# A change to a kernel

A Trainium2 kernel in raw Bass. Each change is traced through the code before it is run; then its result is given, and at the end why.

## The inputs

From the reference program:

~~~python
D_MODEL = 1024
BATCH = 1
SEQ = 512
DEPTH = 1
N_MIXERS = 2
EPS = 1e-6
DSW_PATTERNS = ((128, 1), (512, 4), (2048, 16))
DSW_GROUPS = len(DSW_PATTERNS)
DSW_HEADS = 16
DSW_HEAD_DIM = D_MODEL // DSW_HEADS
DSW_IN_DIM = 3 * DSW_GROUPS * DSW_HEADS * DSW_HEAD_DIM
GLA_HEADS = 4
GLA_DK = D_MODEL // 2
GLA_DV = D_MODEL
GLA_HK = GLA_DK // GLA_HEADS
GLA_HV = GLA_DV // GLA_HEADS
GLA_GATE_RANK = 16
GLA_TAU = 16.0
GLA_CHUNK = 64
GLA_SPLITS = (GLA_DK, 2 * GLA_DK, 2 * GLA_DK + GLA_DV, 2 * GLA_DK + GLA_DV + GLA_GATE_RANK)
GLA_IN_DIM = 2 * GLA_DK + 2 * GLA_DV + GLA_GATE_RANK
FFN_DIM = 2816
CONV_WIDTH = 3
N_ATTN_LAYERS = (DEPTH + 1) // N_MIXERS
N_GLA_LAYERS = DEPTH // N_MIXERS
kernel_name = "hybrid_dilated_attn_gla_convffn_adaln"
_drawn_inputs = setup_inputs
def setup_inputs(seed: int = 0) -> dict:
    key = jax.random.key(seed)
    ks = jax.random.split(key, 20)
    D, F = D_MODEL, FFN_DIM
    def nrm(k, shape, scale):
        return jax.random.normal(k, shape, jnp.float32) * scale
    return {
        "x": nrm(ks[0], (BATCH, SEQ, D), 1.0),
        "c": nrm(ks[1], (BATCH, D), 1.0),
        "w_ada": nrm(ks[2], (DEPTH, D, 6 * D), 0.5 * D ** -0.5),
        "b_ada": nrm(ks[3], (DEPTH, 6 * D), 0.01),
        "norm_mix": 1.0 + nrm(ks[4], (DEPTH, D), 0.01),
        "norm_ffn": 1.0 + nrm(ks[5], (DEPTH, D), 0.01),
        "attn_w_in": nrm(ks[6], (N_ATTN_LAYERS, D, DSW_IN_DIM), D ** -0.5),
        "attn_w_out": nrm(ks[7], (N_ATTN_LAYERS, D, D), D ** -0.5),
        "gla_w_in": nrm(ks[8], (N_GLA_LAYERS, D, GLA_IN_DIM), D ** -0.5),
        "gla_w_gate": nrm(ks[9], (N_GLA_LAYERS, GLA_GATE_RANK, GLA_DK), GLA_GATE_RANK ** -0.5),
        "gla_b_gate": nrm(ks[10], (N_GLA_LAYERS, GLA_DK), 0.01),
        "gla_norm": 1.0 + nrm(ks[11], (N_GLA_LAYERS, GLA_HV), 0.01),
        "gla_w_out": nrm(ks[12], (N_GLA_LAYERS, GLA_DV, D), GLA_DV ** -0.5),
        "ffn_w_up": nrm(ks[13], (DEPTH, D, 2 * F), D ** -0.5),
        "ffn_conv_w": nrm(ks[14], (DEPTH, CONV_WIDTH, F), CONV_WIDTH ** -0.5),
        "ffn_conv_b": nrm(ks[15], (DEPTH, F), 0.01),
        "ffn_w_down": nrm(ks[16], (DEPTH, F, D), F ** -0.5),
        "norm_final": 1.0 + nrm(ks[17], (D,), 0.01),
    }
def setup_inputs(seed=0):
    import zlib
    import numpy as np
    out = dict(_drawn_inputs(seed))
    spreads = {}
    factors = {'b_ada': 6.331, 'norm_mix': 8.0, 'norm_ffn': 8.0, 'ffn_conv_b': 8.0, 'norm_final': 5.746}
    for name, (base, spread) in spreads.items():
        noise = np.random.default_rng([zlib.crc32(name.encode()), seed]).standard_normal(out[name].shape)
        drawn = base * np.exp(spread * noise) if base else spread * noise
        out[name] = __import__('jax').numpy.asarray(drawn.astype(out[name].dtype))
    for name, factor in factors.items():
        out[name] = (out[name] * factor).astype(out[name].dtype)
    return out
~~~

## The kernel

This version passes the check below. Parts that the changes do not touch are left out, as marked.

~~~python
from contextlib import ExitStack
import concourse.bass as bass
from concourse import mybir
F32 = mybir.dt.float32
F32R = mybir.dt.float32r
ACT = mybir.ActivationFunctionType
ALU = mybir.AluOpType
AX = mybir.AxisListType
P = 128
T = 512
D = 1024
KT = D // P
NT = T // P
H, E = 16, 64
PAIRS = H // 2
GROUPS = 3
FF = 2816
FT = FF // P
HALF = T // 2
QUAD = 32
EPS = 1e-6
SCORE_SCALE = float(E) ** -0.5
MASKED = -3.0e38
ROOT_STEPS = 6
MIX_STEPS = 8
STRIPS = 3 * GROUPS
RING = 3
QKV_STRIPS = PAIRS * STRIPS
OUT_STRIPS = KT
FRAW, FRING = 2, 4
# ... lines 31 to 39 stand in the diff
    if s < GROUPS:
        return "v", s
# ... lines 42 to 49 left out
def decoder_layer(nc, x, c, w_ada, b_ada, norm_mix, norm_ffn, attn_w_in, attn_w_out,
                  ffn_w_up, ffn_conv_w, ffn_conv_b, ffn_w_down, norm_final, out):
    x_rows = x[0].rearrange("(i p) d -> i p d", p=P)
    out_rows = out[0].rearrange("(i p) d -> i p d", p=P)
# ... lines 54 to 60 left out
    with ctx:
        def tensor(scope, name, shape, dt=F32):
            return scope.enter_context(nc.sbuf_tensor(name, shape, dt))
        def sem(name):
            return ctx.enter_context(nc.semaphore(name))
        xT = tensor(ctx, "xT", [P, KT, T])
        raw = tensor(ctx, "raw", [P, RING, KT, P])
        wh = tensor(ctx, "wh", [P, FRING, KT, P], F32R)
        wl = tensor(ctx, "wl", [P, FRING, KT, P], F32R)
        ident = tensor(ctx, "ident", [P, P])
# ... lines 71 to 74 left out
        mod_raw = tensor(ctx, "mod_raw", [P, MOD])
        mod = tensor(ctx, "mod", [P, MOD])
        gain = tensor(ctx, "gain", [P, 2, KT])
# ... lines 78 to 84 left out
        root = tensor(ctx, "root", [P, ROOT_STEPS + 1, 3 * NT])
        ssq_o = tensor(ctx, "ssq_o", [P, NT, 2])
# ... lines 87 to 96 left out
        oh = tensor(scope_a, "oh", [P, PAIRS, T], F32R)
        ol = tensor(scope_a, "ol", [P, PAIRS, T], F32R)
        hh = tensor(scope_a, "hh", [P, KT, T], F32R)
# ... lines 100 to 106 stand in the diff
        xr = tensor(scope_s, "xr", [P, KT, T])
        rows_a = tensor(scope_s, "rows_a", [ROWS_A, P])
        rows_b = tensor(scope_s, "rows_b", [ROWS_B, P])
        xn = tensor(scope_s, "xn", [P, 2, T])
        same = tensor(scope_s, "same", [4, P])
        scope_s.close()
        scope_f = ExitStack()
# ... lines 114 to 120 stand in the diff
        act_l = tensor(scope_f, "act_l", [P, FT, T], F32R)
        gate_in = tensor(scope_f, "gate_in", [P, T])
        gate = tensor(scope_f, "gate", [P, T])
# ... lines 124 to 130 left out
        out_n = tensor(scope_e, "out_n", [P, NT, D])
        nfin = tensor(scope_e, "nfin", [P, D])
        scope_e.close()
        banks = [ctx.enter_context(nc.psum_tensor(f"bank{i}", [P, T], F32)) for i in range(8)]
        proj, score, turn, o_acc = banks[0:2], banks[2:4], banks[4:6], banks[6:8]
# ... lines 136 to 138 left out
        ada1_in = [sem(f"ada1_in{i}") for i in range(KT)]
        raw_in = [sem(f"raw_in{i}") for i in range(RING)]
        ada_in = sem("ada_in")
        const_done = sem("const_done")
        cond_step, mod_step = sem("cond_step"), sem("mod_step")
        acc1_step, weighted, pool_acc1_step = sem("acc1_step"), sem("weighted"), sem("pool_acc1_step")
        start_turned = sem("start_turned")
        start_taken = sem("start_taken")
# ... lines 147 to 152 stand in the diff
        mod1_done, mod1_taken = sem("mod1_done"), sem("mod1_taken")
        same_done = sem("same_done")
        h_ready, l_ready = sem("h_ready"), sem("l_ready")
        strip_done, strip_taken = sem("strip_done"), sem("strip_taken")
        tail_done = sem("tail_done")
        acc_step = sem("acc_step")
        y_done = sem("y_done")
# ... lines 160 to 163 left out
        scaled, pv_done = sem("scaled"), sem("pv_done")
        oa_copied, o_summed, oh_done, ol_done = sem("oa_copied"), sem("o_summed"), sem("oh_done"), sem("ol_done")
        x1_done = sem("x1_done")
        scores_seen, strip_seen = sem("scores_seen"), sem("strip_seen")
        fraw_in = [sem(f"fraw_in{i}") for i in range(FRAW)]
# ... lines 169 to 176 stand in the diff
        SCORE_AT = {0: 0, 2: 1, 4: 2, 6: 3}
        TURN_V_AT = {3: 0, 5: 1, 7: 2}
# ... lines 179 to 181 left out
        PV_AT = {14: 0, 15: 1, 16: 2, 17: 3}
        HALVES = 2 * STRIPS
# ... lines 184 to 197 stand in the diff
            return isinstance(n, int) and n == PAIRS - 1
        def qkv_bank(n, par, s):
# ... lines 200 to 206 left out
                return h // 2 + 3 if h < 6 else None
            return h // 2 + 2
# ... lines 209 to 215 stand in the diff
            return slice(at, at + n) if isinstance(at, int) else bass.ds(at, n)
        def bodies(eng, body):
# ... lines 218 to 223 left out
        def p_blocks(j):
            tiles = (2 * (j % 2), 2 * (j % 2) + 1)
            return [(b, part) for b in tiles for part in range(2) if not (j == 0 and b == 0 and part == 0)]
        def tile_of(t, f):
            at = slice(f, f + 1) if isinstance(f, int) else bass.ds(f, 1)
# ... lines 229 to 267 left out
        def _(sp):
            sp.dma_start(cond[:, 0, :], c_cols).then_inc(c_in, 16)
# ... lines 270 to 287 stand in the diff
                    at = {"q": 0, "k": 1, "v": 2}[kind] * GROUPS * D + g * D
                    src = w_qkv[:, :, columns(sp, at + P * n, P)]
# ... lines 290 to 318 left out
            with sp.Fori(1, FT) as f:
                for u in range(2):
                    src = up_columns(f, u)
# ... lines 322 to 324 left out
            with sp.Fori(0, FT // 2) as m:
                for u in range(2):
                    j = UP_STRIPS + 2 * m + u
                    src = w_down[columns(sp, 2 * m + u, 1)].rearrange("a p n -> p (a n)")
                    sp.wait_ge(fh_ready, j - FRAW + 1)
                    sp.wait_ge(fl_ready, j - FRAW + 1)
                    sp.dma_start(raw[:, u].rearrange("p t n -> p (t n)"), src).then_inc(fraw_in[u], 16)
            sp.wait_ge(act_l_done, FT)
# ... lines 333 to 341 stand in the diff
            nc.gpsimd.memset(ones[:], 1.0).then_inc(const_done, 1)
            nc.gpsimd.memset(mask[:], 0.0).then_inc(const_done, 1)
# ... lines 344 to 351 left out
            for r in range(4):
                if r:
                    pool.wait_ge(const_done, 6 + 2 * r)
                part = mask[QUAD * r:QUAD * (r + 1), 0]
# ... lines 356 to 359 left out
            pool.wait_ge(const_done, 14)
            for g in range(2):
# ... lines 362 to 367 stand in the diff
                if t >= 2:
# ... lines 369 to 374 stand in the diff
            for i in range(NT):
                pe.wait_ge(x_in[i], 16)
# ... lines 377 to 381 left out
                last.then_inc(start_turned, 1)
            pe.wait_ge(rows_in, 5 * 16)
# ... lines 384 to 390 stand in the diff
                    last = nc.tensor.transpose(banks[t % 4][:, P * i:P * (i + 1)], xr_nat[:, i, P * t:P * (t + 1)], ident[:])
                last.then_inc(start_turned, 1)
            def start_modulation(c):
                lo, hi = ADA1[c]
# ... lines 395 to 404 stand in the diff
                for s, t in [(s, t) for t in tiles for s in range(RING)]:
                    if t == 0:
                        pe.wait_ge(l_ready, s + 1)
                    if s == 0:
                        pe.wait_ge(hl_done, t + 1)
                    bank = qkv_bank(0, 0, s)
                    if t == 0:
                        pe.wait_ge(start_taken, 2 * KT + 2)
                    nc.tensor.matmul(bank[:], wl[:, s, t], hh[:, t], start=(t == 0), stop=False)
                    nc.tensor.matmul(bank[:], wh[:, s, t], hh[:, t], start=False, stop=False)
# ... lines 415 to 426 stand in the diff
                    nc.tensor.matmul(bank[:], wh[:, slot, t], xh[:, t], start=False, stop=False)
                    last = nc.tensor.matmul(bank[:], wh[:, slot, t], xl[:, t], start=False, stop=(t == KT - 1))
                return last
            def make_scores(n, par, d):
# ... lines 431 to 433 left out
                side, tiles = d // 2, (2 * (d % 2), 2 * (d % 2) + 1)
                for b in tiles:
                    at = HALF * (b % 2)
                    if side == 0:
                        lo = P * max(b - 1, 0)
# ... lines 439 to 556 left out
            for hf in range(2):
                tokens = slice(HALF * hf, HALF * (hf + 1))
# ... lines 559 to 566 left out
                        spread_root(0)
            pe.wait_ge(fl_ready, 2)
# ... lines 569 to 577 stand in the diff
                        nc.tensor.matmul(banks[j][:, tokens], wl_first[:, j, t], fh[:, t, tokens], start=(t == 0), stop=False)
                        nc.tensor.matmul(banks[j][:, tokens], wh_first[:, j, t], fh[:, t, tokens], start=False, stop=False)
# ... lines 580 to 583 left out
            def up(i):
                for w in range(2):
                    for u in range(2):
# ... lines 587 to 593 left out
                        bank, slot = banks[2 * w + u], 2 * w + u
# ... lines 595 to 598 left out
                        last.then_inc(fstrip_done, 1)
            up(0)
            with pe.Fori(1, FT // 2) as i:
# ... lines 602 to 632 stand in the diff
            act.dma_start(rows_a[0:MOD], b_ada[0].rearrange("(r p) -> r p", p=P)).then_inc(rows_in, 16)
            act.dma_start(rows_a[MOD:MOD + KT], norm_mix[0].rearrange("(r p) -> r p", p=P)).then_inc(rows_in, 16)
            act.dma_start(rows_a[MOD + KT:ROWS_A], norm_ffn[0].rearrange("(r p) -> r p", p=P)).then_inc(rows_in, 16)
            act.dma_start(rows_b[0:3 * FT], ffn_conv_w[0].rearrange("k (r p) -> (k r) p", p=P)).then_inc(rows_in, 16)
            act.dma_start(rows_b[3 * FT:ROWS_B], ffn_conv_b[0].rearrange("(r p) -> r p", p=P)).then_inc(rows_in, 16)
# ... lines 638 to 645 left out
            def root_of(q, lo, hi):
                act.wait_ge(norm_step, ROOT_STEPS * q + 1)
                nc.scalar.activation(root[:, 2, lo:hi], root[:, 1, lo:hi], ACT.Sqrt).then_inc(root_done, 1)
# ... lines 649 to 658 left out
            def split_h(sem_in, value, src, dst, free, done):
# ... lines 660 to 662 left out
                nc.scalar.activation(dst, src, ACT.Copy).then_inc(done, 1)
            def split_qkv(n, s):
                g = STRIPS * n + s
                free = None if isinstance(g, int) and g <= RING else (strip_done, g - RING + 1)
                slot = qkv_slot(n, s)
# ... lines 668 to 686 stand in the diff
            def body(n, par, project, attend):
# ... lines 688 to 734 left out
            def square(e):
                o, tokens = X1_STEPS[e]
                act.wait_ge(x1_done, e + 1)
                if e >= 3:
                    act.wait_ge(sq_added, e - 2)
                nc.scalar.activation(sq2[:, e % 2, tokens] if e else sq_sum[:], xT[:, o, tokens], ACT.Square
                                     ).then_inc(sq_done, 1)
# ... lines 742 to 749 stand in the diff
            for e in range(4, 8):
                square(e)
                if e == 5:
# ... lines 753 to 765 stand in the diff
            split_slot(split_h, 2, 2, 32, fh_ready, wh)
# ... lines 767 to 775 left out
            def up(i):
                for w in range(2):
                    f = 2 * i + w
                    for u in range(2):
# ... lines 780 to 783 left out
                        if u == 1:
                            act.wait_ge(fstrip_done, j)
                            nc.scalar.activation(gate_in[:], banks[2 * w][:], ACT.Identity, bias=tap(3, f),
                                                 scale=tap(2, f)).then_inc(tap2_done, 1)
# ... lines 788 to 791 left out
            def down(k, u, pair):
                if not (isinstance(k, int) and k >= FT - 3):
# ... lines 794 to 805 stand in the diff
            nc.vector.tensor_scalar(cond[:, 2], cond[:, 1], 1.0, None, ALU.add).then_inc(cond_step, 1)
            dve.wait_ge(cond_step, 2)
            nc.vector.reciprocal(cond[:, 3], cond[:, 2]).then_inc(cond_step, 1)
            dve.wait_ge(cond_step, 3)
            nc.vector.tensor_tensor(cond[:, 4], cond[:, 0], cond[:, 3], ALU.mult).then_inc(cond_step, 1)
            dve.wait_ge(cond_step, 4)
            def accumulate(c):
# ... lines 813 to 827 stand in the diff
                tokens = X1_STEPS[e][1]
# ... lines 829 to 833 left out
            def inverse_root(q, sums, lo, hi):
                v, y, r = root[:, 1, lo:hi], root[:, 3, lo:hi], root[:, ROOT_STEPS, lo:hi]
                nc.vector.tensor_scalar(v, sums, 1.0 / D, EPS, ALU.mult, ALU.add).then_inc(norm_step, 1)
                dve.wait_ge(root_done, q + 1)
                nc.vector.reciprocal(y, root[:, 2, lo:hi]).then_inc(norm_step, 1)
                dve.wait_ge(norm_step, ROOT_STEPS * q + 2)
                nc.vector.tensor_tensor(root[:, 4, lo:hi], y, y, ALU.mult).then_inc(norm_step, 1)
                dve.wait_ge(norm_step, ROOT_STEPS * q + 3)
                nc.vector.tensor_tensor(root[:, 5, lo:hi], root[:, 4, lo:hi], v, ALU.mult).then_inc(norm_step, 1)
                dve.wait_ge(norm_step, ROOT_STEPS * q + 4)
                nc.vector.tensor_scalar(root[:, 0, lo:hi], root[:, 5, lo:hi], -0.5, 1.5, ALU.mult, ALU.add
                                        ).then_inc(norm_step, 1)
                dve.wait_ge(norm_step, ROOT_STEPS * q + 5)
                nc.vector.tensor_tensor(r, y, root[:, 0, lo:hi], ALU.mult).then_inc(norm_step, 1)
# ... lines 848 to 854 stand in the diff
            dve.wait_ge(const_done, 16)
            nc.vector.tensor_scalar(xn[:, 0, 0:P], banks[7][:, 0:P], 1.0, -MASKED, ALU.subtract, ALU.mult
                                    ).then_inc(same_done, 1)
            dve.wait_ge(same_done, 2)
            nc.vector.tensor_tensor(mask[:, 1, P:HALF], mask[:, 1, P:HALF], xn[:, 0, 0:P], ALU.min).then_inc(same_done, 1)
# ... lines 860 to 863 left out
            def split_qkv(n, s):
                split_l(h_ready, STRIPS * n + s + 1, raw[:, s % RING], wh[:, qkv_slot(n, s)],
                        wl[:, qkv_slot(n, s)], l_ready)
            dve.sem_inc(masked, 1)
            dve.sem_inc(o_summed, 1)
# ... lines 869 to 880 stand in the diff
                                        ).then_inc(mod_step, 1)
                dve.wait_ge(mod_step, 2 * c + 1)
                nc.vector.scalar_tensor_tensor(gain[:, 0, lo:hi], mod[:, KT + lo:KT + hi], 1.0,
                                               cols_a[:, MOD + lo:MOD + hi], ALU.add, ALU.mult).then_inc(mod_step, 1)
                dve.wait_ge(mod_step, 2 * (c + 1))
            def start_tiles(c):
                for t in range(*ADA1[c]):
                    dve.wait_ge(start_taken, KT + 2 + t + 1)
                    if t >= 2:
                        dve.wait_ge(hl_done, t - 1)
                    nc.vector.tensor_scalar(xn[:, t % 2], xr[:, t], gain[:, 0, t:t + 1], mod[:, t:t + 1],
                                            ALU.mult, ALU.add).then_inc(xn_done, 1)
                    dve.wait_ge(xn_done, t + 1)
                    dve.wait_ge(hh_done, t + 1)
# ... lines 895 to 909 stand in the diff
            def mask_scores(n, d):
# ... lines 911 to 913 left out
                for b in (2 * (d % 2), 2 * (d % 2) + 1):
                    lo = P if d == 0 and b == 0 else 0
# ... lines 916 to 932 left out
            def body(n, par, project, attend):
# ... lines 934 to 998 left out
                if attend:
# ... lines 1000 to 1005 left out
                    at = bass.ds(n - 1, 1)
                    nc.vector.tensor_tensor(ol[:, at].rearrange("p a n -> p (a n)"), o_sum[:],
                                            oh[:, at].rearrange("p a n -> p (a n)").bitcast(F32),
                                            ALU.subtract).then_inc(ol_done, 1)
            bodies(dve, body)
# ... lines 1011 to 1020 stand in the diff
                    dve.wait_ge(strip_done, QKV_STRIPS + o + 1)
                else:
                    dve.wait_ge(tail_done, e - OUT_AHEAD + 1)
                nc.vector.scalar_tensor_tensor(xT[:, o, tokens], out_banks[o % 4][:, tokens],
                                               mod[:, 2 * KT + o:2 * KT + o + 1], xT[:, o, tokens],
                                               ALU.mult, ALU.add).then_inc(x1_done, 1)
                if e not in (0, 1, 8):
                    add_square(e - 1)
            def second_root(hf):
                lo = NT + 2 * hf
                dve.wait_ge(sq_summed, hf + 1)
                inverse_root(1 + hf, squares[:, 2 * hf:2 * hf + 2], lo, lo + 2)
                for i in (2 * hf, 2 * hf + 1):
                    nc.vector.tensor_scalar(diag[:, P * i:P * (i + 1)], ident[:], root[:, ROOT_STEPS, NT + i:NT + i + 1],
# ... lines 1035 to 1053 stand in the diff
            for e in range(4, 8):
                add_attention(e)
                if e == 5:
                    split_first(split_l, 0, fl_ready, wl)
# ... lines 1058 to 1076 stand in the diff
                dve.wait_ge(fstrip_done, 2 * f + 2)
                nc.vector.tensor_tensor(gate[:], gate[:], banks[2 * w + 1][:], ALU.mult).then_inc(gated, 1)
                dve.wait_ge(act_h_done, f + 1)
                nc.vector.tensor_tensor(tile_of(act_l, f), gate[:], tile_of(act_h, f).bitcast(F32),
                                        ALU.subtract).then_inc(act_l_done, 1)
# ... lines 1082 to 1097 left out
            gate_branch(FT - 1, 1)
            def down(k, u, pair):
# ... lines 1100 to 1119 stand in the diff
    import numpy as np
    import concourse.bacc as bacc
# ... lines 1122 to 1133 left out
~~~

## The check

Each version is built for the chip and then run in the instruction-level simulator with its race detector on. The run must end, and the outputs must be finite and agree with the reference within bounds. A version can fail by a data race, a semaphore race, a deadlock, NaN or inf, wrong values, a read of memory that it has not written, or a refusal by the build. The simulator fills memory that was never written with NaN and refuses most reads of bytes that still belong to an earlier tile.

## Change 1, to the kernel above

~~~diff
--- before.py
+++ after.py
@@ -31,9 +31,9 @@
 UP_STRIPS = 2 * FT
 PT_RING = 4
 MOD = 6 * KT
+MIDDLE = (2, 6)
 MOD1 = 2 * KT
-HALF_D = D // 2
-ADA1 = ((0, 4), (4, 6), (6, 8))
+ADA1 = ((0, 2), (2, 4), (4, 6), (6, 8))
 ROWS_A = MOD + 2 * KT
 ROWS_B = 4 * FT
 def strip_of(s):
@@ -100,7 +100,7 @@
         hl = tensor(scope_a, "hl", [P, KT, T], F32R)
         scope_a.close()
         scope_s = ExitStack()
-        ada1 = tensor(scope_s, "ada1", [P, KT, 2 * HALF_D])
+        ada1 = tensor(scope_s, "ada1", [P, 2, KT, D // 2])
         acc1 = tensor(scope_s, "acc1", [P, MOD1 * P])
         x_nat = tensor(scope_s, "x_nat", [P, NT, D])
         xr_nat = tensor(scope_s, "xr_nat", [P, NT, D])
@@ -114,7 +114,8 @@
         sq2 = tensor(scope_f, "sq2", [P, 2, T])
         sq_sum = tensor(scope_f, "sq_sum", [P, T])
         diag = tensor(scope_f, "diag", [P, T])
-        xn2 = tensor(scope_f, "xn2", [P, 2, T])
+        xn2 = tensor(scope_f, "xn2", [P, 2, HALF])
+        xs2 = tensor(scope_f, "xs2", [P, 2, HALF])
         fh = tensor(scope_f, "fh", [P, KT, T], F32R)
         fl = tensor(scope_f, "fl", [P, KT, T], F32R)
         act_h = tensor(scope_f, "act_h", [P, FT, T], F32R)
@@ -147,6 +148,7 @@
         sq_done, sq_summed, sq_added = sem("sq_done"), sem("sq_summed"), sem("sq_added")
         row_squares = sem("row_squares")
         norm_step, root_done = sem("norm_step"), sem("root_done")
+        pool_xr_done, shifted = sem("pool_xr_done"), sem("shifted")
         xr_done, diag_done, spread_done = sem("xr_done"), sem("diag_done"), sem("spread_done")
         xn_done = sem("xn_done")
         hh_done, hl_done = sem("hh_done"), sem("hl_done")
@@ -169,8 +171,10 @@
         fh_ready, fl_ready, fstrip_done = sem("fh_ready"), sem("fl_ready"), sem("fstrip_done")
         tap2_done, tap1_done, tap0_done = sem("tap2_done"), sem("tap1_done"), sem("tap0_done")
         gate_done, gated, act_h_done, act_l_done = sem("gate_done"), sem("gated"), sem("act_h_done"), sem("act_l_done")
-        x2_done, nat_done, ssq_done, rstd_step, out_done, stored = (
-            sem("x2_done"), sem("nat_done"), sem("ssq_done"), sem("rstd_step"), sem("out_done"), sem("stored"))
+        x2_done, nat_done, ssq_done, rstd_step, out_done, root_o_done, stored = (
+            sem("x2_done"), sem("nat_done"), sem("ssq_done"), sem("rstd_step"), sem("out_done"),
+            sem("root_o_done"), sem("stored"))
+        gained, out_a_done = sem("gained"), sem("out_a_done")
         block = ctx.enter_context(nc.Block())
         def turns_before(n):
             return 0 if isinstance(n, int) and n == 0 else 6 * n - 4
@@ -184,14 +188,19 @@
         TURN_V_FIRST = {6: 0, 7: 1, 8: 2}
         ADA_READ_FIRST = {4: 0, 5: 1, 6: 2, 7: 3, 12: 4, 13: 5, 14: 6, 15: 7}
         ADA_FIRST = 17
-        FILL_AT = {1: 3, 3: 3, 5: 3, 7: 11, 12: 1, 14: 1, 15: 1, 16: 1, 17: 4}
+        FILL_AT = {1: 3, 3: 3, 5: 3, 7: 10, 12: 3, 14: 1, 15: 1, 17: 4}
         OUT_AHEAD = 4
         out_banks = banks[0:OUT_AHEAD]
         fill_steps = [(o, t) for o in range(OUT_AHEAD) for t in range(KT - 1)]
         X1_STEPS = ([(o, slice(0, T)) for o in range(OUT_AHEAD)] +
                     [(o, slice(HALF * hf, HALF * (hf + 1))) for hf in range(2) for o in range(OUT_AHEAD, OUT_STRIPS)])
-        def start_bank(c, g):
-            return banks[(5 + g, 7, 4)[c]]
+        def start_bank(c):
+            return banks[(5, 6, 7, 4)[c]]
+        BACK_AT = {4: (0,), 5: (1,), 6: (2, 3), 7: (4, 5, 6, 7)}
+        def out_part(t, m):
+            return t[:, m % 4, T * (m // 4):T * (m // 4 + 1)]
+        def y_bank(o):
+            return banks[(o + 4) % 8]
         def is_first(n):
             return isinstance(n, int) and n == 0
         def is_last(n):
@@ -209,7 +218,7 @@
         def out_slot(o):
             return {2: 3, 3: 2}.get(o, o % FRING)
         def ada1_slice(c, t):
-            return ada1[:, t] if c == 0 else ada1[:, 4 * (c - 1) + t // 2, HALF_D * (t % 2):HALF_D * (t % 2 + 1)]
+            return ada1[:, c % 2, t]
         def of_tiles(t, lo, hi):
             return t[:, 0:MOD1].rearrange("p (g t) -> p g t", g=2)[:, :, lo:hi]
         def columns(eng, at, n):
@@ -270,18 +279,25 @@
             for i in range(NT):
                 sp.dma_start(x_nat[:, i, :], x_rows[i]).then_inc(x_in[i], 16)
             ada1_src = ada[:, :, 0:MOD1 * P].rearrange("p t (g n) -> p t g n", g=2)
-            for t in range(KT):
-                sp.dma_start(ada1[:, t].rearrange("p (g n) -> p g n", g=2), ada1_src[:, t, :, 0:HALF_D]
-                             ).then_inc(ada1_in[t], 16)
-            for s in range(RING):
+            def load_ada1(c):
+                lo, hi = ADA1[c]
+                for t in range(KT):
+                    if c == 2:
+                        sp.wait_ge(acc1_step, t + 1)
+                    if c == 3:
+                        sp.wait_ge(pool_acc1_step, max(t, 1))
+                    sp.dma_start(ada1_slice(c, t).rearrange("p (g n) -> p g n", g=2), ada1_src[:, t, :, P * lo:P * hi]
+                                 ).then_inc(ada1_in[4 * (c % 2) + t // 2], 16)
+            def load_first(s):
                 sp.dma_start(raw[:, s], w_qkv[:, :, 2 * GROUPS * D + s * D:2 * GROUPS * D + s * D + P]
                              ).then_inc(raw_in[s], 16)
-            for c in (1, 2):
-                lo, hi = ADA1[c]
-                for t in range(KT):
-                    sp.wait_ge(acc1_step, 4 * (c - 1) + t // 2 + 1)
-                    sp.dma_start(ada1_slice(c, t).rearrange("p (g n) -> p g n", g=2), ada1_src[:, t, :, P * lo:P * hi]
-                                 ).then_inc(ada1_in[4 * (c - 1) + t // 2], 16)
+            load_ada1(0)
+            load_first(0)
+            load_first(1)
+            load_ada1(1)
+            load_first(2)
+            load_ada1(2)
+            load_ada1(3)
             def load_strips(n, first):
                 for s in range(RING if first else 0, STRIPS):
                     kind, g = strip_of(s)
@@ -333,9 +349,10 @@
             sp.wait_ge(fstrip_done, UP_STRIPS)
             sp.dma_start(nfin[:], norm_final.partition_broadcast(P)).then_inc(nfin_in, 16)
             for i in range(NT):
-                sp.wait_ge(out_done, 2 * (i + 1))
-                sp.dma_start(out_rows[i], out_n[:, i, :]).then_inc(stored, 16)
-            sp.wait_ge(stored, 16 * NT)
+                for m, done in ((i, out_a_done), (i + NT, out_done)):
+                    sp.wait_ge(done, i + 1)
+                    sp.dma_start(out_rows[i][:, T * (m // 4):T * (m // 4 + 1)], out_part(out_n, m)).then_inc(stored, 16)
+            sp.wait_ge(stored, 16 * 2 * NT)
         @block.gpsimd
         def _(pool):
             nc.gpsimd.memset(ident[:], 0.0).then_inc(const_done, 1)
@@ -362,6 +379,10 @@
                 part = mask[:, 1, P * g:P * (g + 1)]
                 nc.gpsimd.affine_select(out=part, in_=part, compare_op=ALU.is_ge, fill=MASKED,
                                         base=0, pattern=[[-1, P]], channel_multiplier=1).then_inc(const_done, 1)
+            pool.wait_ge(norm_step, ROOT_STEPS)
+            for i in (2, 3):
+                nc.gpsimd.tensor_scalar(xr_nat[:, i], x_nat[:, i], root[:, ROOT_STEPS, i:i + 1], 0.0, ALU.mult, ALU.add
+                                        ).then_inc(pool_xr_done, 1)
             part = acc1[:, 2 * P * ADA1[1][0]:2 * P * ADA1[1][1]]
             for t in range(1, KT):
                 pool.wait_ge(weighted, t + 1)
@@ -369,6 +390,15 @@
                     pool.wait_ge(pool_acc1_step, t - 1)
                 nc.gpsimd.tensor_tensor(part, ada1_slice(1, 0) if t == 1 else part, ada1_slice(1, t), ALU.add
                                         ).then_inc(pool_acc1_step, 1)
+            for t in range(*MIDDLE):
+                pool.wait_ge(xn_done, t + 1)
+                nc.gpsimd.tensor_tensor(hl[:, t], xn[:, t % 2], hh[:, t].bitcast(F32), ALU.subtract).then_inc(hl_done, 1)
+            for hf in range(2):
+                for t in range(KT):
+                    pool.wait_ge(shifted, KT * hf + t + 1)
+                    nc.gpsimd.tensor_tensor(fl[:, t, HALF * hf:HALF * (hf + 1)], xs2[:, t % 2],
+                                            fh[:, t, HALF * hf:HALF * (hf + 1)].bitcast(F32), ALU.subtract
+                                            ).then_inc(hl_done, 1)
         @block.tensor
         def _(pe):
             pe.wait_ge(const_done, 16)
@@ -384,7 +414,8 @@
             nc.tensor.transpose(banks[4][:, 0:ROWS_A], rows_a[:], ident[0:ROWS_A, 0:ROWS_A])
             nc.tensor.transpose(banks[4][:, P:P + ROWS_B], rows_b[:], ident[0:ROWS_B, 0:ROWS_B]).then_inc(start_turned, 1)
             nc.tensor.matmul(banks[7][:, 0:P], same[:], same[:], start=True, stop=True).then_inc(same_done, 1)
-            pe.wait_ge(xr_done, NT)
+            pe.wait_ge(xr_done, 2)
+            pe.wait_ge(pool_xr_done, 2)
             for t in range(KT):
                 pe.wait_ge(start_taken, KT + 2 + t - 3 if t >= 4 else KT - 3 + t)
                 for i in range(NT):
@@ -395,10 +426,10 @@
                 if c == 1:
                     pe.wait_ge(pool_acc1_step, KT - 1)
                 else:
-                    pe.wait_ge(acc1_step, KT * (1 + c // 2))
+                    pe.wait_ge(acc1_step, KT * max(c, 1))
                 for i in range(2 * (hi - lo)):
                     at = P * (2 * lo + i)
-                    last = nc.tensor.transpose(start_bank(c, i // 4)[:, P * (i % 4):P * (i % 4 + 1)], acc1[:, at:at + P],
+                    last = nc.tensor.transpose(start_bank(c)[:, P * i:P * (i + 1)], acc1[:, at:at + P],
                                                ident[:])
                 last.then_inc(mod1_done, 1)
             def start_strips(tiles):
@@ -415,12 +446,9 @@
                     last = nc.tensor.matmul(bank[:], wh[:, s, t], hl[:, t], start=False, stop=(t == KT - 1))
                     if t == KT - 1:
                         last.then_inc(strip_done, 1)
-            start_modulation(0)
-            start_strips(range(0, 3))
-            start_modulation(1)
-            start_strips(range(3, 5))
-            start_modulation(2)
-            start_strips(range(5, KT))
+            for c, tiles in enumerate(ADA1):
+                start_modulation(c)
+                start_strips(range(*tiles))
             def half_strip(bank, slot, half, xh, xl):
                 for t in range(half * KT // 2, (half + 1) * KT // 2):
                     nc.tensor.matmul(bank[:], wl[:, slot, t], xh[:, t], start=(t == 0), stop=False)
@@ -569,9 +597,9 @@
             for hf in range(2):
                 tokens = slice(HALF * hf, HALF * (hf + 1))
                 for t in range(KT):
-                    if hf == 0 and t == 4:
+                    if hf == 0 and t == 3:
                         sum_squares(1)
-                    if hf == 0 and t == 7:
+                    if hf == 0 and t == 6:
                         spread_root(1)
                     pe.wait_ge(hl_done, KT * (hf + 1) + t + 1)
                     for j in range(2):
@@ -602,31 +630,38 @@
                 up(i)
             def down(k, u, pair):
                 static = isinstance(k, int)
-                final, slot = static and k == FT - 1, u
+                if static and k >= FT - 2:
+                    return
+                slot = u
                 pe.wait_ge(fl_ready, UP_STRIPS + k + 1)
                 pe.wait_ge(act_l_done, k + 1)
                 for o in range(KT):
                     if static and k == 0 and o in (4, 6):
                         pe.wait_ge(gated, FT - 1 + (o == 6))
-                    start, stop = static and k == 0, final
+                    start = static and k == 0
                     at = slice(k, k + 1) if static else bass.ds(k, 1)
                     xh = act_h[:, at].rearrange("p a n -> p (a n)")
                     xl = act_l[:, at].rearrange("p a n -> p (a n)")
-                    y = banks[(o + 4) % 8]
+                    y = y_bank(o)
                     nc.tensor.matmul(y[:], wl[:, slot, o], xh, start=start, stop=False)
                     nc.tensor.matmul(y[:], wh[:, slot, o], xh, start=False, stop=False)
-                    last = nc.tensor.matmul(y[:], wh[:, slot, o], xl, start=False, stop=stop)
-                    if final:
-                        last.then_inc(y_done, 1)
-                if not final:
-                    last.then_inc(fstrip_done, 1)
+                    last = nc.tensor.matmul(y[:], wh[:, slot, o], xl, start=False, stop=False)
+                last.then_inc(fstrip_done, 1)
             downs(pe, down)
-            for hf in range(2):
-                pe.wait_ge(x2_done, KT // 2 * (hf + 1))
-                for i in range(NT):
-                    for o in range(4):
-                        last = nc.tensor.transpose(banks[4 * (1 - hf) + i][:, P * o:P * (o + 1)],
-                                                   xT[:, 4 * hf + o, P * i:P * (i + 1)], ident[:])
+            pe.wait_ge(fl_ready, UP_STRIPS + FT)
+            pe.wait_ge(act_l_done, FT)
+            for o in range(KT):
+                for k in (FT - 2, FT - 1):
+                    slot = k % FRING
+                    nc.tensor.matmul(y_bank(o)[:], wl[:, slot, o], act_h[:, k], start=False, stop=False)
+                    nc.tensor.matmul(y_bank(o)[:], wh[:, slot, o], act_h[:, k], start=False, stop=False)
+                    last = nc.tensor.matmul(y_bank(o)[:], wh[:, slot, o], act_l[:, k], start=False, stop=(k == FT - 1))
+                last.then_inc(y_done, 1)
+                for m in BACK_AT.get(o, ()):
+                    pe.wait_ge(x2_done, 4 if m < 4 else KT if m < 6 else KT + 1)
+                    for q in range(4):
+                        last = nc.tensor.transpose(y_bank(m)[:, P * q:P * (q + 1)],
+                                                   xT[:, 4 * (m // 4) + q, P * (m % 4):P * (m % 4 + 1)], ident[:])
                     last.then_inc(nat_done, 1)
         @block.scalar
         def _(act):
@@ -668,19 +703,28 @@
                 split_h(raw_in[s % RING], 16 * (GROUPS * n + s // RING + 1), raw[:, s % RING], wh[:, slot],
                         free, h_ready)
             def weigh_ada1(t):
-                act.wait_ge(ada1_in[t // 2], 48)
+                act.wait_ge(ada1_in[4 + t // 2], 32)
                 for k in (t, t + 1):
                     nc.scalar.activation(ada1_slice(1, k), ada1_slice(1, k), ACT.Copy, scale=cond[:, 4, k:k + 1]
                                          ).then_inc(weighted, 1)
-            for s in range(RING):
-                split_qkv(0, s)
-            for c, (lo, hi) in enumerate(ADA1):
+            def start_high(c):
                 act.wait_ge(mod_step, 2 * (c + 1))
-                for t in range(lo, hi):
+                for t in range(*ADA1[c]):
                     nc.scalar.activation(hh[:, t], xr[:, t], ACT.Identity, bias=mod[:, t:t + 1],
                                          scale=gain[:, 0, t:t + 1]).then_inc(hh_done, 1)
-                    if c == 0:
-                        weigh_ada1(2 * t)
+                    if t in range(*MIDDLE):
+                        act.wait_ge(hl_done, t - 1)
+                        nc.scalar.activation(xn[:, t % 2], xr[:, t], ACT.Identity, bias=mod[:, t:t + 1],
+                                             scale=gain[:, 0, t:t + 1]).then_inc(xn_done, 1)
+            split_qkv(0, 0)
+            split_qkv(0, 1)
+            weigh_ada1(0)
+            start_high(0)
+            for t in (2, 4, 6):
+                weigh_ada1(t)
+            split_qkv(0, 2)
+            for c in (1, 2, 3):
+                start_high(c)
             def take_turn(n, use, dst):
                 act.wait_ge(turned[1], turns_before(n) + use + 1)
                 nc.scalar.activation(dst, turn[1][:], ACT.Copy).then_inc(turn_taken[1], 1)
@@ -742,8 +786,11 @@
             def high_part(hf, t):
                 tokens = slice(HALF * hf, HALF * (hf + 1))
                 act.wait_ge(xn_done, KT * (hf + 1) + t + 1)
-                nc.scalar.activation(fh[:, t, tokens], xn2[:, t % 2, tokens], ACT.Identity,
-                                     bias=mod[:, 3 * KT + t:3 * KT + t + 1]).then_inc(hh_done, 1)
+                shift = mod[:, 3 * KT + t:3 * KT + t + 1]
+                nc.scalar.activation(fh[:, t, tokens], xn2[:, t % 2], ACT.Identity, bias=shift).then_inc(hh_done, 1)
+                if KT * hf + t >= 2:
+                    act.wait_ge(hl_done, KT * (hf + 1) + t - 1)
+                nc.scalar.activation(xs2[:, t % 2], xn2[:, t % 2], ACT.Identity, bias=shift).then_inc(shifted, 1)
             for o in range(OUT_AHEAD):
                 split_out(split_h, OUT_AHEAD + o, h_ready, wh)
                 square(o)
@@ -753,13 +800,15 @@
                     split_first(split_h, 0, fh_ready, wh)
             root_of(1, NT, NT + 2)
             split_first(split_h, 1, fh_ready, wh)
-            for e in range(8, 11):
-                square(e)
-            for t in range(3):
-                high_part(0, t)
+            square(8)
+            square(9)
+            high_part(0, 0)
+            high_part(0, 1)
+            square(10)
+            high_part(0, 2)
             square(11)
-            for t in range(3, 5):
-                high_part(0, t)
+            high_part(0, 3)
+            high_part(0, 4)
             root_of(2, NT + 2, 2 * NT)
             for t in range(5, KT):
                 high_part(0, t)
@@ -794,12 +843,20 @@
                     split_down(split_h, k, u, pair, fh_ready, wh)
             downs(act, down)
             nc.scalar.activation(warm[:, 1:2], ones[:, 0:1], ACT.Sqrt)
-            for hf in range(2):
-                for i in range(NT):
-                    act.wait_ge(nat_done, NT * hf + i + 1)
-                    nc.scalar.activation(out_n[:, i, T * hf:T * (hf + 1)], banks[4 * (1 - hf) + i][:], ACT.Square,
-                                         accum_out=ssq_o[:, i, hf:hf + 1]).then_inc(ssq_done, 1)
-            root_of(3, 2 * NT, 3 * NT)
+            for m in range(2 * NT):
+                act.wait_ge(nat_done, m + 1)
+                nc.scalar.activation(out_part(out_n, m), y_bank(m)[:], ACT.Square,
+                                     accum_out=ssq_o[:, m % 4, m // 4:m // 4 + 1]).then_inc(ssq_done, 1)
+                if m in (5, 7):
+                    pair = (m - 5) // 2
+                    act.wait_ge(rstd_step, 2 + 3 * pair)
+                    lo = 2 * NT + 2 * pair
+                    nc.scalar.activation(root[:, 2, lo:lo + 2], root[:, 1, lo:lo + 2], ACT.Sqrt).then_inc(root_o_done, 1)
+            for i in range(NT):
+                act.wait_ge(gained, NT)
+                act.wait_ge(rstd_step, 3 * (i // 2) + 3)
+                nc.scalar.activation(out_part(out_n, i), out_part(out_n, i), ACT.Copy,
+                                     scale=root[:, ROOT_STEPS, 2 * NT + i:2 * NT + i + 1]).then_inc(out_a_done, 1)
         @block.vector
         def _(dve):
             dve.wait_ge(cond_step, 1)
@@ -813,15 +870,13 @@
                 lo, hi = ADA1[c]
                 part = acc1[:, 2 * P * lo:2 * P * hi]
                 for t in range(KT):
-                    if c == 0:
-                        dve.wait_ge(ada1_in[t], 16)
-                    elif t % 2 == 0:
-                        dve.wait_ge(ada1_in[4 + t // 2], 48)
+                    if t % 2 == 0:
+                        dve.wait_ge(ada1_in[4 * (c % 2) + t // 2], 32 * (1 + c // 2))
                     if t == 0:
                         nc.vector.tensor_scalar(part, ada1_slice(c, 0), cond[:, 4, 0:1], None, ALU.mult
                                                 ).then_inc(acc1_step, 1)
                     else:
-                        dve.wait_ge(acc1_step, KT * (c // 2) + t)
+                        dve.wait_ge(acc1_step, KT * max(c - 1, 0) + t)
                         nc.vector.scalar_tensor_tensor(part, ada1_slice(c, t), cond[:, 4, t:t + 1], part,
                                                        ALU.mult, ALU.add).then_inc(acc1_step, 1)
             def add_square(e):
@@ -848,7 +903,7 @@
                 dve.wait_ge(norm_step, ROOT_STEPS * (q + 1))
             dve.wait_ge(row_squares, NT)
             inverse_root(0, root[:, 0, 0:NT], 0, NT)
-            for i in range(NT):
+            for i in range(2):
                 nc.vector.tensor_scalar(xr_nat[:, i], x_nat[:, i], root[:, ROOT_STEPS, i:i + 1], None, ALU.mult
                                         ).then_inc(xr_done, 1)
             dve.wait_ge(same_done, 1)
@@ -869,12 +924,9 @@
             def start_gains(c):
                 lo, hi = ADA1[c]
                 dve.wait_ge(mod1_done, c + 1)
-                for g in range(2):
-                    w = hi - lo
-                    src = start_bank(c, g)[:] if c == 0 else start_bank(c, 0)[:, P * w * g:P * w * (g + 1)]
-                    last = nc.vector.tensor_reduce(mod_raw[:, KT * g + lo:KT * g + hi],
-                                                   src.rearrange("p (t n) -> p t n", n=P), AX.X, ALU.add)
-                last.then_inc(mod1_taken, 1)
+                nc.vector.tensor_reduce(of_tiles(mod_raw, lo, hi),
+                                        start_bank(c)[:].rearrange("p (g t n) -> p g t n", g=2, n=P), AX.X, ALU.add
+                                        ).then_inc(mod1_taken, 1)
                 dve.wait_ge(mod1_taken, c + 1)
                 dve.wait_ge(start_taken, KT + 2)
                 nc.vector.tensor_tensor(of_tiles(mod, lo, hi), of_tiles(mod_raw, lo, hi), of_tiles(cols_a, lo, hi), ALU.add
@@ -895,15 +947,17 @@
                     nc.vector.tensor_tensor(hl[:, t], xn[:, t % 2], hh[:, t].bitcast(F32), ALU.subtract
                                             ).then_inc(hl_done, 1)
             accumulate(0)
-            for s in range(RING):
-                split_qkv(0, s)
+            split_qkv(0, 0)
             start_gains(0)
+            split_qkv(0, 1)
             start_tiles(0)
+            split_qkv(0, 2)
             accumulate(2)
             start_gains(1)
-            start_tiles(1)
             start_gains(2)
-            start_tiles(2)
+            accumulate(3)
+            start_gains(3)
+            start_tiles(3)
             def take_turn(n, use, dst):
                 dve.wait_ge(turned[0], turns_before(n) + use + 1)
                 nc.vector.tensor_copy(dst, turn[0][:]).then_inc(turn_taken[0], 1)
@@ -1011,10 +1065,10 @@
             dve.wait_ge(turn_taken[1], turns_before(PAIRS - 1) + 2)
             nc.vector.tensor_tensor(mod[:, MOD1:MOD], mod_raw[:, MOD1:MOD], cols_a[:, MOD1:MOD], ALU.add
                                     ).then_inc(mod_step, 1)
-            dve.wait_ge(mod_step, 7)
+            dve.wait_ge(mod_step, 2 * len(ADA1) + 1)
             nc.vector.scalar_tensor_tensor(gain[:, 1], mod[:, 4 * KT:5 * KT], 1.0, cols_a[:, MOD + KT:MOD + 2 * KT],
                                            ALU.add, ALU.mult).then_inc(mod_step, 1)
-            dve.wait_ge(mod_step, 8)
+            dve.wait_ge(mod_step, 2 * len(ADA1) + 2)
             def add_attention(e):
                 o, tokens = X1_STEPS[e]
                 if e < OUT_AHEAD:
@@ -1035,19 +1089,12 @@
                                             None, ALU.mult).then_inc(diag_done, 1)
             def second_norm(hf, t):
                 tokens = slice(HALF * hf, HALF * (hf + 1))
-                done = KT * (hf + 1)
                 if t == 0:
                     dve.wait_ge(spread_done, hf + 1)
-                if t < KT:
-                    if t >= 2:
-                        dve.wait_ge(hl_done, done + t - 1)
-                    nc.vector.scalar_tensor_tensor(xn2[:, t % 2, tokens], xT[:, t, tokens], gain[:, 1, t:t + 1],
-                                                   o_acc[hf][:, 0:HALF], ALU.mult, ALU.mult).then_inc(xn_done, 1)
-                if t >= 1:
-                    dve.wait_ge(hh_done, done + t)
-                    nc.vector.scalar_tensor_tensor(fl[:, t - 1, tokens], xn2[:, (t - 1) % 2, tokens],
-                                                   mod[:, 3 * KT + t - 1:3 * KT + t], fh[:, t - 1, tokens].bitcast(F32),
-                                                   ALU.add, ALU.subtract).then_inc(hl_done, 1)
+                if KT * hf + t >= 2:
+                    dve.wait_ge(shifted, KT * hf + t - 1)
+                nc.vector.scalar_tensor_tensor(xn2[:, t % 2], xT[:, t, tokens], gain[:, 1, t:t + 1],
+                                               o_acc[hf][:, 0:HALF], ALU.mult, ALU.mult).then_inc(xn_done, 1)
             for o in range(OUT_AHEAD):
                 add_attention(o)
                 split_out(split_l, OUT_AHEAD + o, l_ready, wl)
@@ -1058,19 +1105,21 @@
             add_square(7)
             second_root(0)
             split_first(split_l, 1, fl_ready, wl)
-            for e in range(8, 11):
-                add_attention(e)
-            for t in range(3):
-                second_norm(0, t)
+            add_attention(8)
+            add_attention(9)
+            second_norm(0, 0)
+            second_norm(0, 1)
+            add_attention(10)
+            second_norm(0, 2)
             add_attention(11)
             add_square(11)
-            for t in range(3, 5):
-                second_norm(0, t)
+            second_norm(0, 3)
+            second_norm(0, 4)
             second_root(1)
-            for t in range(5, KT + 1):
+            for t in range(5, KT):
                 second_norm(0, t)
             split_slot(split_l, 2, 2, 32, fl_ready, wl)
-            for t in range(KT + 1):
+            for t in range(KT):
                 second_norm(1, t)
             def gate_branch(f, w):
                 dve.wait_ge(gate_done, f + 1)
@@ -1100,20 +1149,47 @@
                 if not (isinstance(k, int) and k >= FT - 3):
                     split_down(split_l, k, u, pair, fl_ready, wl)
             downs(dve, down)
-            for o in range(KT):
+            def add_ffn(o, tokens=slice(0, T)):
                 dve.wait_ge(y_done, o + 1)
-                nc.vector.scalar_tensor_tensor(xT[:, o], banks[(o + 4) % 8][:], mod[:, 5 * KT + o:5 * KT + o + 1],
-                                               xT[:, o], ALU.mult, ALU.add).then_inc(x2_done, 1)
-            dve.wait_ge(ssq_done, 2 * NT)
-            nc.vector.tensor_tensor(root[:, 0, 2 * NT:3 * NT], ssq_o[:, :, 0], ssq_o[:, :, 1], ALU.add).then_inc(rstd_step, 1)
-            dve.wait_ge(rstd_step, 1)
-            inverse_root(3, root[:, 0, 2 * NT:3 * NT], 2 * NT, 3 * NT)
+                nc.vector.scalar_tensor_tensor(xT[:, o, tokens], y_bank(o)[:, tokens], mod[:, 5 * KT + o:5 * KT + o + 1],
+                                               xT[:, o, tokens], ALU.mult, ALU.add).then_inc(x2_done, 1)
+            def last_root(pair):
+                lo = 2 * NT + 2 * pair
+                at = slice(2 * pair, 2 * pair + 2)
+                dve.wait_ge(ssq_done, NT + 2 * (pair + 1))
+                nc.vector.tensor_tensor(root[:, 0, lo:lo + 2], ssq_o[:, at, 0], ssq_o[:, at, 1], ALU.add).then_inc(rstd_step, 1)
+                dve.wait_ge(rstd_step, 3 * pair + 1)
+                nc.vector.tensor_scalar(root[:, 1, lo:lo + 2], root[:, 0, lo:lo + 2], 1.0 / D, EPS, ALU.mult, ALU.add
+                                        ).then_inc(rstd_step, 1)
+                dve.wait_ge(root_o_done, pair + 1)
+                nc.vector.reciprocal(root[:, ROOT_STEPS, lo:lo + 2], root[:, 2, lo:lo + 2]).then_inc(rstd_step, 1)
+                dve.wait_ge(rstd_step, 3 * pair + 3)
+            def add_gain(m):
+                dve.wait_ge(ssq_done, m + 1)
+                nc.vector.tensor_tensor(out_part(out_n, m), y_bank(m)[:], nfin[:, T * (m // 4):T * (m // 4 + 1)], ALU.mult
+                                        ).then_inc(gained, 1)
+            def output(m):
+                nc.vector.scalar_tensor_tensor(out_part(out_n, m), y_bank(m)[:],
+                                               root[:, ROOT_STEPS, 2 * NT + m % 4:2 * NT + m % 4 + 1],
+                                               nfin[:, T * (m // 4):T * (m // 4 + 1)], ALU.mult, ALU.mult
+                                               ).then_inc(out_done, 1)
+            for o in range(5):
+                add_ffn(o)
             dve.wait_ge(nfin_in, 16)
-            for i in range(NT):
-                for hf in range(2):
-                    nc.vector.scalar_tensor_tensor(out_n[:, i, T * hf:T * (hf + 1)], banks[4 * (1 - hf) + i][:],
-                                                   root[:, ROOT_STEPS, 2 * NT + i:2 * NT + i + 1], nfin[:, T * hf:T * (hf + 1)],
-                                                   ALU.mult, ALU.mult).then_inc(out_done, 1)
+            add_ffn(5)
+            add_gain(0)
+            add_ffn(6)
+            add_gain(1)
+            add_ffn(7, slice(0, HALF))
+            add_ffn(7, slice(HALF, T))
+            add_gain(2)
+            add_gain(3)
+            last_root(0)
+            output(4)
+            output(5)
+            last_root(1)
+            output(6)
+            output(7)
 _INS = ["x", "c", "w_ada", "b_ada", "norm_mix", "norm_ffn", "attn_w_in", "attn_w_out",
         "ffn_w_up", "ffn_conv_w", "ffn_conv_b", "ffn_w_down", "norm_final"]
 def kernel(**inputs):
~~~

### Trace

1. Diff in order.
- Constants: `ADA1` goes to four pieces of two tiles; `MIDDLE = (2, 6)`.
- `ada1` becomes `[P, 2, KT, 512]`; `xn2` shrinks and `xs2` is added.
- New semaphores: `pool_xr_done`, `shifted`, `root_o_done`, `gained`, `out_a_done`.
- `FILL_AT` is redistributed. `start_bank` is now banks 5, 6, 7, 4. `BACK_AT`, `out_part` and `y_bank` are new.
- SP: loads per piece, and the output stored in eight parts.
- Pool: `xr_nat` 2 and 3, `hl` tiles 2..5, all of `fl`.
- PE: modulation per piece, squares moved to t=3 and 6, last two down strips fused, transposes interleaved.
- ACT: `start_high`, `xs2`, tail by `m`, final scaling.
- DVE: accumulations, gains, second norm, output tail.

2. Sizes. `ada1` was 8·1024 floats and is 2·8·512: both 32 KiB. `xn2` plus `xs2` is 2·256+2·256 floats, the old 4 KiB, so `fh` keeps its offset. `acc1` pieces are `2P*lo:2P*hi`, 512 columns, equal to one slice.

3. Do reloads overwrite unread slices? Piece 2 refills half 0 after `acc1_step` t+1, when `accumulate(0)` has read slice t. Piece 3 refills half 1 after `pool_acc1_step` max(t,1). Pool step 1 reads slices 0 and 1, step 7 reads slice 7. Each semaphore gets two DMAs per piece: waits are 32, then 64. The first DMA of piece 2 on `ada1_in[1]` needs `acc1_step` 3, past DVE's wait for 32. For piece 3 on `ada1_in[5]`, pool step 2 needs `weighted` 3, past ACT's wait. Only the full count is accepted at each wait.

4. Counts. `accumulate` runs for c=0, 2, 3 with bases 0, 8, 16. PE waits 8, 16, 24 through `KT * max(c, 1)`, and pool count 7 for c=1. Four transposes fill one bank. The reduce reads `[P,2,2,128]` and writes `of_tiles` `[P,2,2]`; the g-major order agrees. `mod_step` reaches 8, so the later waits 9 and 10 fit.

5. Banks 5, 6, 7, 4. Bank 7 held the `same` product. DVE reads it before `accumulate(0)`, and PE reuses it only after `acc1_step` 16. Bank 4's columns were taken before `start_strips` passed `start_taken` 18. PE's tiles 6, 7 wait for `hl_done`, which DVE gives after `start_gains(3)`, so later use of bank 4 follows the read.

6. Start-up cycle? ACT splits strips 0 and 1, weighs slices 0 and 1, then waits `mod_step` 2. DVE needs `accumulate(0)`, `h_ready` 1, `mod1_done` 1 from PE and `start_taken` 10 to give it, and none of these waits for `mod_step` 2. DVE's `split_qkv(0, 2)` follows `start_tiles(0)`, and ACT's split 2 follows its high tiles, with no reverse wait. Pool first waits `norm_step` 6, exactly the six increments of `inverse_root(0)`. It writes rows 2 and 3 of `xr_nat`, and PE waits for both owners.

7. `xn_done` and `hl_done` now have several incrementing engines. Can DVE tile 6 satisfy Pool's wait for tile 5? DVE itself waits only for `hl_done` 5 there. But it first passes `start_gains(3)`, needing `mod1_done` 4. PE issues that after `start_strips(range(4, 6))`, whose tile 5 waits `hl_done` 6. So Pool finished tile 5, and `xn_done` was 6 already. At the other handover, `mod1_done` 2 follows PE's wait for `hl_done` 2, so ACT's tile 2 comes after both DVE tiles. Inside the middle, tile 4 in slot 0 waits `hl_done` 3, meaning Pool finished tile 2. Tile 5 waits 4. No increment overtakes another.

8. Pool reads `hh` while waiting only for `xn_done`. ACT issues `hh`, then `xn`, and the increment is on the second. The Trainium skill's PSUM page describes ScalarE's queue as strict FIFO, and engine-attached updates fire on completion, which covers the older instruction if execution is FIFO too. The same applies to `fh` and `shifted`. All Pool operands are SBUF.

9. Second norm, item i=8·hf+t. DVE rewrites slot i%2 of `xn2` after `shifted` i-1, so item i-2 was read by both ACT instructions. ACT rewrites `xs2` after `hl_done` 8+i-1, so Pool finished item i-2. Item 2: waits 1 and 9; item 15: 14 and 22. Pool's increments take `hl_done` from 9 to 24, matching PE's waits.

10. Order around `square(10)`. DVE: additions 8, 9, norms 0, 1, addition 10, norm 2, addition 11, its square, norms 3, 4, root. ACT mirrors this. Addition 11 adds square 10, already issued by ACT after item 1. PE before `sum_squares(1)` needs items 0..2 only, none of which needs that sum. Item 5 needs the second root, which needs the sum at t=3; PE reaches it first. `spread_root(1)` at t=6 follows item 5. The exact place of `spread_root(0)` is in left-out lines. Norm 0 now precedes additions 10 and 11; the printed lines show no cycle through that.

11. `FILL_AT` sums to 3+3+3+10+3+1+1+4=28, equal to 4·7. Cumulative use at h=12 is 22, so step 21, (o=3,t=0), moves from h=14 to h=12 on bank 3. The guard for the bank and strip is left out. Scores were last issued at h=6, so time has passed, but the closing wait is not printed. This stays open.

12. Down tail. Strips 20 and 21 use slots 0 and 1 by `k % FRING`; 44 is divisible by 4. The body of `downs` is left out, but earlier code tests static `k >= FT - 3`. Losing `fstrip_done` 65 matters only to a wait above 64; the ring formula for the last strip, j=65, needs 62. PE waits `fl_ready` 66 and `act_l_done` 22. Accumulation continues with `start=False` and stops at k=21.

13. Transposes back. m=0..3 go to banks 4..7 after `x2_done` 4, when features 0..3 were read out. m=4, 5 wait 8: seven full additions plus the first half of feature 7, exactly tokens 0..255. m=6, 7 wait 9. DVE's `add_gain(0)` before `add_ffn(6)` needs only m=0, made at o=4; `add_gain(1)` needs m=1 from o=5. No cycle.

14. Early `out_n` writes while PE reads strips 20 and 21 of `act_h`/`act_l`: do they alias? If `scope_e` starts where `scope_f` does, `out_n` spans 0..16 KiB, while `act_h` begins at 4+2+2+2+2+16+16=44 KiB. The opening of `scope_e` is left out. The `nfin` load, which waits for `fstrip_done` 44 and can run beside the last down strips, fits such a placement but does not prove it.

15. Output values. Pair 0 sums m=0,1,4,5 after `ssq_done` 6; pair 1 after 8. ACT's square roots wait `rstd_step` 2 and 5; reciprocals give 3 and 6. Refinement is gone; the Trainium skill's ScalarE page measures sqrt at no more than 58 ULP on [1,2), a relative error of some 1e-6. Parts 0..3 are y·nfin, then scaled by ACT after `gained` 4; parts 4..7 are made by `output`. Each `add_gain(m)` waits `ssq_done` m+1, keeping ACT and DVE apart on the bank and on `out_n`. SP waits i+1 on each semaphore and 128 for the eight stores.

16. No printed line yields a fault. The riskiest new access is the Pool read of `xn` beside mixed increments, closed by PE's `pe.wait_ge(hl_done, t + 1)` ahead of `start_modulation(3)`. The unseen guard of the earlier fill and the unseen scope placement keep some doubt. The forecast is a pass.

Verdict before the run: it passes the check (chance of passing: 77 in 100).

### Result

The version passed the check.

## Why change 1 passed

A near version failed with a data race:

~~~text
RaceCondition: Single-core race (core 0)
READ(mod) without proper synchronization with prior op WRITE(mod) which is DVE instruction #878, but this READ is only synchronized with DVE instructions through #876.
Prior Instruction I-4994 : DVE TensorTensor wait:S[turn_taken1]>=40 out=[dt.float32@mod_set+16:[[48, 128], [1, 32]]] in=[dt.float32@mod_raw_set+16:[[48, 128], [1, 32]], dt.float32@cols_a_set+16:[[64, 128], [1, 32]]] op=AluOpType.add  update:S[mod_step]++1
[cut]
~~~

From that version to this one (the hunks that bear on the fault; 8 others are left out):

~~~diff
--- before.py
+++ after.py
@@ -1065,8 +1066,8 @@
             nc.vector.tensor_tensor(mod[:, MOD1:MOD], mod_raw[:, MOD1:MOD], cols_a[:, MOD1:MOD], ALU.add
                                     ).then_inc(mod_step, 1)
-            dve.wait_ge(mod_step, 7)
+            dve.wait_ge(mod_step, 2 * len(ADA1) + 1)
             nc.vector.scalar_tensor_tensor(gain[:, 1], mod[:, 4 * KT:5 * KT], 1.0, cols_a[:, MOD + KT:MOD + 2 * KT],
                                            ALU.add, ALU.mult).then_inc(mod_step, 1)
-            dve.wait_ge(mod_step, 8)
+            dve.wait_ge(mod_step, 2 * len(ADA1) + 2)
             def add_attention(e):
                 o, tokens = X1_STEPS[e]
~~~

Cutting `ADA1` from three pieces to four moves every later value of `mod_step`. Each `start_gains(c)` adds two increments, so the start now ends at 8 where it ended at 6. The late sum that writes `mod[:, MOD1:MOD]` is increment 9, and the one that writes `gain[:, 1]` is increment 10.

The near version still had `dve.wait_ge(mod_step, 7)` and `dve.wait_ge(mod_step, 8)`. The start alone had already met both, so neither waited for the sum. Its message names that sum as the prior write: `mod_set+16`, 32 columns, `update:S[mod_step]++1`. The reading instruction is cut; it is likely the next one, which takes `mod[:, 4 * KT:5 * KT]`.

This version waits `2 * len(ADA1) + 1` = 9 before that read and `2 * len(ADA1) + 2` = 10 after the gain. In the passing kernel before the change, three pieces gave 6, and the literals 7 and 8 were right.

The rule fits the message: to the race detector, a same-engine read after a write on VectorE needs a semaphore wait that covers the write, or an explicit drain; that the DRAIN after each op does not supply it agrees with the Trainium skill's VectorE page. The near version on a chip is not run.

The trace in hindsight. Step 4 decided the point that the near run exposes: "mod_step reaches 8, so the later waits 9 and 10 fit", recounted as 4·2, +1, +2. Step 16 ranked Pool's read of `xn`, beside the mixed increments of `xn_done`, as riskiest instead; steps 3, 7, 9 and 13 recount correctly.

Step 15 is false in "a relative error of some 1e-6": 58 ULP near 1 is 58 · 1.19e-7, about 7e-6.

Steps 10, 11, 12 and 14 rested partly on left-out lines: the place of `spread_root(0)`, the guard of the earlier fill, the body of `downs` and the opening of `scope_e`. The pass settles these doubts for the simulator only. Step 8's reliance on ScalarE order, hedged with "if execution is FIFO too", is likewise not settled for a chip.

To carry over. When a change alters how many pieces increment a shared semaphore, recount every later literal wait on it, those in phases far from the edited loop included: a wait that earlier increments already meet orders nothing after the later increment it was meant for, even between two instructions of VectorE.
